# A change to a kernel

A Trainium2 kernel in raw Bass. Each change is traced through the code before it is run; then its result is given, and at the end why.

## The inputs

From the reference program:

~~~python
D_MODEL = 1024
BATCH = 1
SEQ = 1024
DEPTH = 2
DEC_BATCH = 8
DEC_SEQ = 8
PAST_LEN = 2048
PAGE_SIZE = 128
F32 = jnp.float32
N_EVEN = (DEPTH + 1) // 2
N_ODD = DEPTH // 2
GLA_HEADS = 4
GLA_DK = 64
GLA_DV = 128
GLA_GATE_RANK = 16
GLA_TAU = 16.0
GLA_CHUNK = 16
DSA_HEADS = 8
DSA_KV_HEADS = 2
DSA_GROUP = DSA_HEADS // DSA_KV_HEADS
HEAD_DIM = 64
IDX_HEADS = 8
IDX_DIM = 64
DSA_TOPK = 256
DSA_QBLOCK = 128
SWA_HEADS = 16
SWA_KV_HEADS = 4
SWA_GROUP = SWA_HEADS // SWA_KV_HEADS
WINDOW = 128
ROPE_THETA = 150000.0
D_FF = -(-8 * D_MODEL // (3 * 256)) * 256
ALPHA = (2.0 * DEPTH) ** 0.25
BETA = (8.0 * DEPTH) ** -0.25
LN_EPS = 1e-5
RMS_EPS = 1e-6
EVEN_COLS = (GLA_HEADS * GLA_DK, GLA_HEADS * GLA_DK, GLA_HEADS * GLA_DV, GLA_HEADS * GLA_DV, GLA_GATE_RANK,
             DSA_HEADS * HEAD_DIM, DSA_KV_HEADS * HEAD_DIM, DSA_KV_HEADS * HEAD_DIM,
             IDX_HEADS * IDX_DIM, IDX_DIM, IDX_HEADS)
EVEN_MIX = GLA_HEADS * GLA_DV + DSA_HEADS * HEAD_DIM
def setup_inputs(seed: int = 0) -> dict:
    key = jax.random.key(seed)
    ks = iter(jax.random.split(key, 32))
    nrm = lambda shape, scale: jax.random.normal(next(ks), shape, F32) * scale
    n_pages = PAST_LEN // PAGE_SIZE
    n_used = DEC_BATCH * n_pages
    n_pool = n_used + (n_used + 3) // 4
    perm = jax.random.permutation(next(ks), n_pool)
    page_table = perm[:n_used].reshape(DEC_BATCH, n_pages).astype(jnp.int32)
    return {
        "x_prompt": nrm((BATCH, SEQ, D_MODEL), 1.0),
        "x_sample": nrm((DEC_BATCH, DEC_SEQ, D_MODEL), 1.0),
        "cache_k": nrm((N_EVEN, n_pool, PAGE_SIZE, DSA_KV_HEADS, HEAD_DIM), 1.0),
        "cache_v": nrm((N_EVEN, n_pool, PAGE_SIZE, DSA_KV_HEADS, HEAD_DIM), 1.0),
        "cache_idx": nrm((N_EVEN, n_pool, PAGE_SIZE, IDX_DIM), 1.0),
        "state_gla": nrm((N_EVEN, DEC_BATCH, GLA_HEADS, GLA_DK, GLA_DV), 1.0),
        "state_swa_k": nrm((N_ODD, DEC_BATCH, WINDOW, SWA_KV_HEADS, HEAD_DIM), 1.0),
        "state_swa_v": nrm((N_ODD, DEC_BATCH, WINDOW, SWA_KV_HEADS, HEAD_DIM), 1.0),
        "page_table": page_table,
        "w_in_even": nrm((N_EVEN, D_MODEL, sum(EVEN_COLS)), D_MODEL ** -0.5),
        "gla_gate_w2": nrm((N_EVEN, GLA_GATE_RANK, GLA_HEADS * GLA_DK), GLA_GATE_RANK ** -0.5),
        "gla_gate_b": nrm((N_EVEN, GLA_HEADS * GLA_DK), 0.1),
        "gla_norm_g": 1.0 + nrm((N_EVEN, GLA_DV), 0.02),
        "w_out_even": nrm((N_EVEN, EVEN_MIX, D_MODEL), EVEN_MIX ** -0.5 * BETA),
        "w_in_odd": nrm((N_ODD, D_MODEL, sum(ODD_COLS)), D_MODEL ** -0.5),
        "swa_sinks": nrm((N_ODD, SWA_HEADS), 1.0),
        "w_out_odd": nrm((N_ODD, ODD_MIX, D_MODEL), ODD_MIX ** -0.5 * BETA),
        "ffn_w_gu": nrm((DEPTH, D_MODEL, 2 * D_FF), D_MODEL ** -0.5),
        "ffn_w_down": nrm((DEPTH, D_FF, D_MODEL), D_FF ** -0.5 * BETA),
        "ln_g": 1.0 + nrm((DEPTH, 2, D_MODEL), 0.02),
        "ln_b": nrm((DEPTH, 2, D_MODEL), 0.02),
    }
def setup_inputs(seed=0):
    import zlib
    import numpy as np
    out = dict(_drawn_inputs(seed))
    spreads = {}
    factors = {'gla_norm_g': 31.054,
     'swa_sinks': 8.0,
     'cache_k': 4.07,
     'cache_v': 3.288,
     'cache_idx': 3.466}
    for name, (base, spread) in spreads.items():
        noise = np.random.default_rng([zlib.crc32(name.encode()), seed]).standard_normal(out[name].shape)
        drawn = base * np.exp(spread * noise) if base else spread * noise
        out[name] = __import__('jax').numpy.asarray(drawn.astype(out[name].dtype))
    for name, factor in factors.items():
        out[name] = (out[name] * factor).astype(out[name].dtype)
    return out
~~~

## The kernel

This version passes the check below. Parts that the changes do not touch are left out, as marked.

~~~python
from contextlib import ExitStack
import math
import concourse.bass as bass
from concourse import mybir
ALU = mybir.AluOpType
ACT = mybir.ActivationFunctionType
AX_X = mybir.AxisListType.X
F32 = mybir.dt.float32
F32R = mybir.dt.float32r
BF16 = mybir.dt.bfloat16
I32 = mybir.dt.int32
U8 = mybir.dt.uint8
P = 128
D = 1024
KD = D // P
# ... lines 16 to 18 left out
NTOK = SEQ + NS
# ... lines 20 to 28 left out
D_FF = 2816
KF = D_FF // P
# ... lines 31 to 45 left out
def load_pages(eng, pages, n_pool, b, j0, j1, places, group=4):
# ... lines 47 to 53 left out
def bcast_rows(ap1d, n, parts=P):
# ... lines 55 to 88 left out
    w_v = A["w_in_even"][0].rearrange("(k p) n -> p k n", p=P)
# ... lines 90 to 108 left out
        sb = lambda n, s, d=F32: ctx.enter_context(nc.sbuf_tensor(f"ine_{n}", s, d))
        sem = lambda n: st.sem(f"ine_{n}")
        raws = [sb("w", [P, KD, NP])]
        w_hi, w_lo = sb("w_hi", [P, RING, NP], F32R), sb("w_lo", [P, RING, NP], F32R)
        x_hi, x_lo = sb("x_hi", [P, KD, NTOK], F32R), sb("x_lo", [P, KD, NTOK], F32R)
# ... lines 114 to 116 left out
        ps = ctx.enter_context(nc.psum_tensor("ine_ps", [P, 8, 512], F32))
        w_in, w_split_hi, w_split, block_done = [sem("w_in0"), sem("w_in1")], sem("w_split_hi"), sem("w_split"), sem("block_done")
# ... lines 119 to 161 left out
        def split_hi(act, c, k):
            g = KD * c + k
            if k == 0:
                act.wait_ge(w_in[side(c)], landed[c])
            if g >= RING:
                wait_block(act, g - RING)
            nc.scalar.copy(w_hi[:, g % RING, 0:width[c]], raw_of(c)[:, k, 0:width[c]]).then_inc(w_split_hi, 1)
        def split_lo(eng, subtract, c, k):
            g, n = KD * c + k, width[c]
            eng.wait_ge(w_split_hi, g + 1)
            subtract(w_lo[:, g % RING, 0:n], raw_of(c)[:, k, 0:n], w_hi[:, g % RING, 0:n].bitcast(F32), ALU.subtract).then_inc(w_split, 1)
# ... lines 173 to 300 left out
            def _(pool):
                pool.wait_ge(pin, 16)
                load_index(pool, 0, 0, PAGES, 1)
                pool.wait_ge(t_done, 2 * TILES)
                load_index(pool, 2, 0, PAGES, 1)
                wait_staged(pool)
                load_index(pool, 4, 0, PAGES, 1)
                pool.wait_ge(it_done, NQ)
                load_index(pool, 6, 0, PAGES, 1)
                pool.wait_ge(lst_done, 1)
                for f in range(2):
                    pool.dma_start(oth[NS * f:NS * f + NS, :], lst[NS * (1 - f):NS * (1 - f) + NS, :]).then_inc(oth_in, 16)
# ... lines 313 to 382 left out
            def x_part(t, j):
                i, h = j // 2, j % 2
                return t[:, 4 * h:4 * h + 4, i * P:i * P + rows(i)]
# ... lines 386 to 490 left out
        A_sb = gsb("A", [P, 2, 2, P])
# ... lines 492 to 505 left out
        silu_done, gate_done = gsem("silu_done"), gsem("gate_done")
# ... lines 507 to 911 left out
def dsa_out(nc, st, A, C, O, YTs, hT, bias_ahead):
# ... lines 913 to 916 left out
    T_GR, T_DQ, T_END = 0, 512, 1024
# ... lines 918 to 925 left out
        first, again = all_dots(S0 + 1, range(2)), all_dots(S0 + 1, range(2, 4))
# ... lines 927 to 975 left out
    with ExitStack() as ctx:
        sb = lambda n, s, d=F32: ctx.enter_context(nc.sbuf_tensor(f"dsa_{n}", s, d))
        sem = lambda n: st.sem(f"dsa_{n}")
# ... lines 979 to 986 left out
        IQ = sb("IQ", [P, RING_Q, 512])
        identb = sb("identb", [P, P], BF16)
        causal = sb("causal", [P, P])
        Pb, PT = sb("P", [P, 2, SEQ]), sb("PT", [P, 2, NT, P])
        mx, nm, sm, rs = sb("mx", [P, 2]), sb("nm", [P, 2]), sb("sm", [P, 2, NH]), sb("rs", [P, NH])
        wbuf, gb = sb("wo", [P, 2, KD, 512]), sb("gb", [P, 2, D])
        X, YT = sb("X", [P, RING_X, D]), sb("YT", [P, 2, KD, P])
        stats, mv, rstd = sb("stats", [P, NO, 12]), sb("mv", [P, NO, 2]), sb("rstd", [P, NO, 1])
        ps = ctx.enter_context(nc.psum_tensor("dsa_ps", [P, 8, 512], F32))
        gain_in = sem("gain_in")
        cin, w_in, x_in, saved = (sem("const_in"), [sem("w_in0"), sem("w_in1")], [sem(f"x_in{k}") for k in range(RING_X)],
                                  sem("x_saved"))
# ... lines 999 to 1022 left out
        with nc.Block() as block:
# ... lines 1024 to 1233 left out
            def _(act):
                def first_copy(u):
                    act.wait_ge(p7_done, pass_no[u] + 1)
                    b7, full = first_bank(u), first_bank(u).rearrange("p (a t) -> p a t", a=4)
# ... lines 1238 to 1244 left out
                def query_copy(name):
                    kind, s = name
                    act.wait_ge(t_done, number[name] + 1)
                    to = iqT[:, :, :] if kind == "iq" else qT[:, s % 2, :, :]
# ... lines 1249 to 1309 left out
                for n, (i, m) in enumerate(UNITS):
                    mine = unit_dots.get((i, m), [])
# ... lines 1312 to 1375 left out
            def _(dve):
# ... lines 1377 to 1405 left out
                def top_round(s, k):
                    t = BLOCK[s]
                    L = (t + 1) * P
                    if k == 0:
                        dve.wait_ge(dots_added, dot_no[("dots", t, 7, chunks(t) - 1)] + 1)
                        link(nc.vector.tensor_tensor(sc[:, L - P:L], sc[:, L - P:L], causal[:, :], ALU.add))
                    src = sc if k == 0 else wk
                    link(nc.vector.max(m8[:, :], src[:, 0:L]))
                    link(nc.vector.match_replace(wk[:, 0:L], m8[:, :], src[:, 0:L], TAKEN))
                    if k == 0:
                        dve.sem_inc(search_begun, 1)
                    if k == TOPK // 8 - 1:
                        nc.vector.tensor_scalar(bias[:, s % RING_B, 0:L], wk[:, 0:L], -2e38, NEG, ALU.is_ge, ALU.mult).then_inc(b_done, 1)
# ... lines 1419 to 1428 left out
                def scaled_outputs(i):
                    T = tile(i)
# ... lines 1431 to 1433 left out
                    for kv in range(2):
                        ins = nc.vector.tensor_tensor(
                            T[:, T_DQ + kv * 256:T_DQ + (kv + 1) * 256].rearrange("p (g d) -> p g d", g=4),
                            ps[:, 6, kv * 256:(kv + 1) * 256].rearrange("p (g d) -> p g d", g=4),
                            rs[:, kv::2].unsqueeze(2).to_broadcast([P, 4, HD]), ALU.mult)
                    ins.then_inc(y_done, 1)
                for h in range(2):
                    row_max(0, h)
# ... lines 1442 to 1451 stand in the diff
                    for s, k in mine[early:]:
                        top_round(s, k)
                    if m == 2:
# ... lines 1455 to 1468 left out
def dsa_sample(nc, st, A, C, O, Hs, XT, bias_ahead):
# ... lines 1470 to 1475 left out
    with ExitStack() as ctx:
        sb = lambda n, s, d=F32: ctx.enter_context(nc.sbuf_tensor(f"smp_{n}", s, d))
        sem = lambda n: st.sem(f"smp_{n}")
        pages = sb("pages", [1, NB * PAGES], I32)
        KI, IQ = sb("KI", [P, NT, W_KI]), sb("IQ", [P, AHEAD, 512])
# ... lines 1481 to 1489 left out
        Pb, PT = sb("P", [P, LK]), sb("PT", [P, PAGES + 1, P])
# ... lines 1491 to 1493 left out
        ps = ctx.enter_context(nc.psum_tensor("smp_ps", [P, 8, 512], F32))
# ... lines 1495 to 1516 left out
        def load(eng, b):
            if b >= 4:
                eng.wait_ge(kt_done, 4 * (b - 3))
            key_of = lambda j: Kp[:, b % 4, j, :].rearrange("p o c -> p (o c)")
            value_of = lambda j: Vp[:, b, j, :].rearrange("p o c -> p (o c)")
            load_pages(eng, pages, n_pool, b, 0, PAGES, [(A["cache_k"][0], key_of, k_in[b % 4]), (A["cache_v"][0], value_of, v_in[b])])
        with nc.Block() as block:
# ... lines 1524 to 1541 left out
            def _(pool):
                pool.wait_ge(pin, 16)
                for b in (1, 3, 5, 7):
                    load(pool, b)
                for p in range(NP_):
                    pool.wait_ge(y_done, p + 1)
                    for b2 in range(2):
                        pool.dma_start(bass.AP(scr_y.tensor, (2 * p + b2) * DEC_SEQ * 512, [[HD, 8], [512, DEC_SEQ], [1, HD]]),
                                       yq[64 * b2:64 * b2 + 64, p, :]).then_inc(y_out, 16)
                pool.wait_ge(y_out, 32 * NP_)
                pool.dma_start(Hs[0:NS, C_DQ:C_DQ + 512], scr_y).then_inc(y_in, 16)
                pool.wait_ge(y_in, 16)
# ... lines 1554 to 1694 left out
            def _(dve):
# ... lines 1696 to 1725 left out
                first = len([u for u in dots if u[0] == 0])
# ... lines 1727 to 1753 left out
class LayerNorm:
# ... lines 1755 to 1758 left out
        sb = lambda n, s: ctx.enter_context(nc.sbuf_tensor(f"{tag}_{n}", s, F32))
# ... lines 1760 to 1763 left out
    def load(self, eng):
        for k in range(2):
            eng.dma_start(self.gb[:, k, :], self.src[k]).then_inc(self.gb_in, 16)
    def dve_half_stats(self, i, h, link):
        link(self.nc.vector.bn_stats(self.stats[0:rows(i), i, 6 * h:6 * h + 6], self.X[0:rows(i), i, 512 * h:512 * h + 512]))
    def dve_center(self, dve, i, link):
        r, v, x = rows(i), self.nc.vector, self.X[0:rows(i), i, :]
        link(v.bn_aggr(self.mv[0:r, i, :], self.stats[0:r, i, :]))
        v.tensor_scalar(self.mv[0:r, i, 1:2], self.mv[0:r, i, 1:2], LN_EPS, None, ALU.add).then_inc(self.var_ready, 1)
        if i == 0:
            dve.wait_ge(self.gb_in, 32)
        v.scalar_tensor_tensor(out=x, in0=x, scalar=self.mv[0:r, i, 0:1], in1=self.gb[0:r, 0, :],
                               op0=ALU.subtract, op1=ALU.mult).then_inc(self.gained, 1)
# ... lines 1777 to 1787 left out
        dve.wait_ge(self.std_ready, i + 1)
        self.nc.vector.reciprocal(self.rstd[0:r, i, :], self.rstd[0:r, i, :]).then_inc(self.rstd_ready, 1)
    def pool(self, pool, i):
# ... lines 1791 to 1901 stand in the diff
    w_v = A["ffn_w_down"][l].rearrange("(k p) n -> p k n", p=P)
    order = [(c, k) for c in range(LAST - 1) for k in range(KF)]
    for k in range(KF):
        order += [(LAST - 1, k)] + ([(LAST, k - 1)] if k >= 1 else [])
    order.append((LAST, KF - 1))
    at = {ck: n for n, ck in enumerate(order)}
    groups = [(k0, min(k0 + AG, KF)) for k0 in range(0, KF, AG)]
    NG = len(groups)
    with ExitStack() as ctx:
        sb = lambda n, s, d=F32: ctx.enter_context(nc.sbuf_tensor(f"{tag}_{n}", s, d))
        sem = lambda n: st.sem(f"{tag}_{n}")
        X, raw = sb("X", [P, TILES, D]), sb("w", [P, RAW, NF])
        w_hi, w_lo = sb("w_hi", [P, KF, NF], F32R), sb("w_lo", [P, KF, NF], F32R)
        a_hi, a_lo = sb("a_hi", [P, 2, NTOK], F32R), sb("a_lo", [P, 2, NTOK], F32R)
        ps = ctx.enter_context(nc.psum_tensor(f"{tag}_ps", [P, 8, 512], F32))
        ln = LayerNorm(st, ctx, f"{tag}_ln", l, 1, X, A)
        w_in = [sem(f"w_in{q}") for q in range(RAW)]
        w_hi_done, w_split, a_hi_done, a_split = sem("w_hi_done"), sem("w_split"), sem("a_hi_done"), sem("a_split")
# ... lines 1920 to 1925 stand in the diff
            return ps[0:rows(i), (5, 0, 1)[i % 3], 0:NF]
        def wait_block(eng, c, k):
            if k == KF - 1:
                eng.wait_ge(bank_done, NB * (c + 1))
            else:
                eng.wait_ge(block_done, (KF - 1) * c + k + 1)
        def wait_a_slot(eng, n):
            if n >= KF * LAST + 2:
                eng.wait_ge(unit_done, n - 2 - KF * LAST + 1)
            elif n >= 2:
                wait_block(eng, (n - 2) // KF, (n - 2) % KF)
# ... lines 1937 to 1939 left out
        with nc.Block() as block:
            @block.sync
            def _(sp):
                for n, (c, k) in enumerate(order):
                    if n >= RAW:
                        sp.wait_ge(w_split, n - RAW + 1)
                    sp.dma_start(raw[:, n % RAW, :], w_v[:, k, NF * c:NF * c + NF]).then_inc(w_in[n % RAW], 16)
                    if n == RAW:
                        ln.load(sp)
                for i in range(TILES):
                    sp.wait_ge(ln.norm_done, i + 1)
                    sp.dma_start(y_out(i), X[0:rows(i), i, :]).then_inc(stored, 16)
                sp.wait_ge(stored, 16 * TILES)
# ... lines 1953 to 2002 left out
            def _(act):
                def w_part(c, k):
                    n = at[(c, k)]
                    act.wait_ge(w_in[n % RAW], 16 * (n // RAW + 1))
                    if c >= 1:
                        wait_block(act, c - 1, k)
                    nc.scalar.copy(w_hi[:, k, :], raw[:, n % RAW, :]).then_inc(w_hi_done, 1)
                def tile_split(i, g):
# ... lines 2011 to 2013 left out
                    nc.scalar.copy(tile_part(a_hi, n % 2, i, g), aT[:, k0:k1, i * P:i * P + rows(i)]).then_inc(a_hi_done, 1)
# ... lines 2015 to 2019 left out
                                       ps[:, 6 + j % 2, :].rearrange("p (k t) -> p k t", k=4)[:, :, 0:r]).then_inc(t_copied, 1)
                for c in range(LAST):
                    for k in range(KF):
# ... lines 2023 to 2028 stand in the diff
                for i in range(TILES):
                    for g in range(NG):
                        tile_split(i, g)
                        if i == 0 and g == 1:
                            w_part(LAST, KF - 1)
# ... lines 2034 to 2037 left out
                    if XT is not None and i >= 3:
# ... lines 2039 to 2042 left out
                if XT is not None:
                    for i in range(TILES - 3, TILES):
# ... lines 2045 to 2050 stand in the diff
                    ln.pool(pool, i)
            @block.vector
            def _(dve):
                link = chained(dve, dch)
                def add(c, i, src):
                    xs = X[0:rows(i), i, NF * c:NF * c + NF]
                    nc.vector.scalar_tensor_tensor(out=xs, in0=xs, scalar=ALPHA, in1=src, op0=ALU.mult,
                                                   op1=ALU.add).then_inc(added, 1)
                def w_part(c, k):
                    n = at[(c, k)]
                    dve.wait_ge(w_hi_done, n + 1)
                    nc.vector.tensor_tensor(w_lo[:, k, :], raw[:, n % RAW, :], w_hi[:, k, :].bitcast(F32),
                                            ALU.subtract).then_inc(w_split, 1)
                def tile_split(i, g):
# ... lines 2065 to 2067 left out
                    nc.vector.tensor_tensor(tile_part(a_lo, n % 2, i, g), aT[:, k0:k1, i * P:i * P + rows(i)],
                                            tile_part(a_hi, n % 2, i, g).bitcast(F32), ALU.subtract).then_inc(a_split, 1)
# ... lines 2070 to 2114 left out
def odd_in_projection(nc, st, C, w, XT, H):
# ... lines 2116 to 2120 left out
    w_v = w.rearrange("(k p) n -> p k n", p=P)
    with ExitStack() as ctx:
        sb = lambda n, s, d=F32, **kw: ctx.enter_context(nc.sbuf_tensor(f"{tag}_{n}", s, d, **kw))
        sem = lambda n: st.sem(f"{tag}_{n}")
        raw = sb("w", [P, KD, NP])
        w_hi, w_lo = sb("w_hi", [P, RING, NP], F32R), sb("w_lo", [P, RING, NP], F32R)
        x_hi, x_lo = sb("x_hi", [P, KD, NTOK], F32R), sb("x_lo", [P, KD, NTOK], F32R)
        cs, sn = sb("cos", [P, TILES, 32]), sb("sin", [P, TILES, 32])
        xc, xs = sb("xc", [P, TILES, 4, 2, 32]), sb("xs", [P, 2, 4, 2, 32])
        ps = ctx.enter_context(nc.psum_tensor(f"{tag}_ps", [P, 8, 512], F32))
        w_in, w_split_hi, w_split, block_done = sem("w_in"), sem("w_split_hi"), sem("w_split"), sem("block_done")
# ... lines 2132 to 2145 left out
            def _(sp):
                for c in range(NCH):
                    if c >= 1:
                        sp.wait_ge(w_split, KD * c)
                    for a, b, n in chunks[c]:
                        sp.dma_start(raw[:, :, a:a + n], w_v[:, :, b:b + n]).then_inc(w_in, 16)
                    if c == 0:
                        sp.dma_start(cs[:, :, :], C["cos"]).then_inc(cin, 16)
                        sp.dma_start(sn[:, :, :], C["sin"]).then_inc(cin, 16)
# ... lines 2155 to 2185 left out
            def _(act):
                for c in range(NCH):
                    for k in range(KD):
                        if c == 0:
                            nc.scalar.copy(x_hi[:, k, :], XT[:, k, :]).then_inc(x_split_hi, 1)
                        g = KD * c + k
                        if k == 0:
                            act.wait_ge(w_in, landed[c])
                        if g >= RING:
                            wait_block(act, g - RING)
                        nc.scalar.copy(w_hi[:, g % RING, :], raw[:, k, :]).then_inc(w_split_hi, 1)
                        if k == RING - 1 and c >= 1:
                            copy_out(act, nc.scalar.copy, 0, act_evac, c - 1)
                copy_out(act, nc.scalar.copy, 0, act_evac, NCH - 1)
# ... lines 2200 to 2246 left out
def swa_out(nc, st, A, C, O, H, YTs, hT):
# ... lines 2248 to 2271 left out
    with ExitStack() as ctx:
        sb = lambda n, s, d=F32: ctx.enter_context(nc.sbuf_tensor(f"odd_{n}", s, d))
        sem = lambda n: st.sem(f"odd_{n}")
        wbuf, gb = sb("w", [P, 2, KD, 512]), sb("gb", [P, 2, D])
        X = sb("X", [P, 4, D])
# ... lines 2277 to 2281 left out
        Pb, PT, YT = sb("P", [P, 2, 4, 2 * P]), sb("PT", [P, 2, 8, P]), sb("YT", [P, 2, KD, P])
        ps = ctx.enter_context(nc.psum_tensor("odd_ps", [P, 8, 512], F32))
        gain_in = sem("gain_in")
        cin, w_in, x_in, saved, stored = (sem("const_in"), [sem("w_in0"), sem("w_in1")], [sem(f"x_in{k}") for k in range(4)],
                                          sem("x_saved"), sem("stored"))
# ... lines 2287 to 2289 left out
        o_done, y_done, mm_done, added = sem("o"), sem("y"), sem("mm_done"), sem("added")
# ... lines 2291 to 2532 left out
            def _(pool):
                pool.wait_ge(gain_in, 32)
                for j in range(NO):
                    r = rows(out_tile[j])
                    pool.wait_ge(scaled, j + 1)
                    nc.gpsimd.tensor_tensor(X[0:r, j % 4, :], X[0:r, j % 4, :], gb[0:r, 1, :], ALU.add).then_inc(norm_done, 1)
# ... lines 2539 to 2629 left out
def swa_sample(nc, st, A, C, O, H, XT):
    NB, NK = DEC_BATCH, P + DEC_SEQ
    scr = nc.dram_tensor("scratch_ys", (NS, D), F32, kind="Internal").ap()
    T = H[:, NT, :]
    with ExitStack() as ctx:
        sb = lambda n, s, d=F32: ctx.enter_context(nc.sbuf_tensor(f"sws_{n}", s, d))
        sem = lambda n: st.sem(f"sws_{n}")
# ... lines 2637 to 2642 left out
        Pb, PT = sb("P", [P, NB, NK]), sb("PT", [P, NB, P])
        PTn = sb("PTn", [DEC_SEQ, NB, P])
        yq, Y = sb("yq", [P, NB, HD]), sb("Y", [NS, D])
        ps = ctx.enter_context(nc.psum_tensor("sws_ps", [P, 8, 512], F32))
# ... lines 2647 to 2653 left out
        with nc.Block() as block:
# ... lines 2655 to 2753 left out
            def _(dve):
# ... lines 2755 to 2766 left out
                nc.vector.tensor_scalar(es[:, :], nm[:, :], sink[:, 0:1], None, ALU.add).then_inc(m_done, 1)
# ... lines 2768 to 2773 left out
                for kv in range(4):
                    r, v = slice(32 * kv, 32 * kv + 32), kv % 2
                    ins = nc.vector.tensor_tensor(
                        yq[r, :, :], ps[r, 0:2, :].rearrange("p c (b d) -> p (c b) d", b=4)[:, :, v * HD:(v + 1) * HD],
                        rs[r, :].unsqueeze(2).to_broadcast([32, NB, HD]), ALU.mult)
                ins.then_inc(y_done, 1)
# ... lines 2780 to 2790 stand in the diff
    with ExitStack() as rest_of_a:
        rest_of_a.enter_context(nc.sbuf_tensor("aT0_rest", [P, KF - KD, NTOK], F32, side="right"))
        ffn_down(nc, st, A, 0, "ffn0d", aT, XT, y_out)
    st.end_phase()
    return XT, place
def rest(nc, st, A, C, O, hT, hs):
# ... lines 2797 to 2801 left out
    hs = ExitStack()
    with ExitStack() as mix:
        H = mix.enter_context(nc.sbuf_tensor("H1", [P, TILES, SCOLS], F32))
        odd_in_projection(nc, st, C, A["w_in_odd"][0], XT, H)
        place.close()
        hT = hs.enter_context(nc.sbuf_tensor("hT_odd", [P, KD, NTOK], F32, side="right"))
        YTs = mix.enter_context(nc.sbuf_tensor("YT_sample", [P, KD, NS], F32))
        swa_sample(nc, st, A, C, O, H, YTs)
        st.end_phase()
        swa_out(nc, st, A, C, O, H, YTs, hT)
# ... lines 2812 to 2822 stand in the diff
class State:
    def __init__(self, nc, ctx):
        self.nc, self.ctx = nc, ctx
# ... lines 2826 to 2831 stand in the diff
        self.phase_sems.append(s)
        return s
    def end_phase(self):
# ... lines 2835 to 2837 left out
    def sbuf(self, name, shape, dt=F32):
        return self.ctx.enter_context(self.nc.sbuf_tensor(name, shape, dt))
def build(nc, A, C, O):
    with ExitStack() as ctx:
        st = State(nc, ctx)
        st.ident = st.sbuf("ident", [P, P])
# ... lines 2844 to 2846 left out
            def _(sp):
                sp.dma_start(st.ident[:, :], C["ident"]).then_inc(s_c, 16)
                sp.wait_ge(s_c, 16)
# ... lines 2850 to 2854 left out
        with ExitStack() as mix:
            Hs = mix.enter_context(nc.sbuf_tensor("Hs", [P, C_END], F32))
            with ExitStack() as mixp:
                H = mixp.enter_context(nc.sbuf_tensor("H", [P, NT, C_DK], F32))
# ... lines 2859 to 2864 left out
        hs = ExitStack()
        hT = hs.enter_context(nc.sbuf_tensor("hT_even", [P, KD, NTOK], F32))
# ... lines 2867 to 2876 left out
def shape_constants():
# ... lines 2878 to 2892 left out
    sp = np.zeros((64, 4, 128), np.float32)
# ... lines 2894 to 2903 left out
    a, k2 = np.arange(128)[:, None], np.arange(256)[None, :]
# ... lines 2905 to 2913 left out
def kernel(**inputs):
# ... lines 2915 to 2919 left out
    arrays, A, C, O = {}, {}, {}, []
    for name in _INS:
        a = _np.ascontiguousarray(inputs[name])
        arrays[f"in_{name}_dram"] = a
        A[name] = nc.dram_tensor(f"in_{name}_dram", a.shape, _mybir.dt.from_np(a.dtype), kind="ExternalInput").ap()
# ... lines 2925 to 2933 left out
~~~

## The check

Each version is built for the chip and then run in the instruction-level simulator with its race detector on. The run must end, and the outputs must be finite and agree with the reference within bounds. A version can fail by a data race, a semaphore race, a deadlock, NaN or inf, wrong values, a read of memory that it has not written, or a refusal by the build. The simulator fills memory that was never written with NaN and refuses most reads of bytes that still belong to an earlier tile. The race detector takes semaphore waits and drains, with what follows from them, as order. Queue order serves between TensorE's matmuls and transposes, except in the row-tile case below; on another engine it does not order a compute instruction's write after an earlier compute instruction's read, whatever the distance. It also counts as data races, when nothing orders them, two engines on one PSUM bank and 32-partition quadrant, reads included; two matmuls from different row tiles of one tiling mode into one bank and quadrant; and two Pool instructions in which different Q7 cores both read or both write the same 16 partitions, the cores being counted from each operand's start partition. A wait on an engine's compute instruction covers its earlier compute instructions. Most reads of SBUF or PSUM bytes last written under another tensor's name are refused, padding included.

## Change 1, to the kernel above

~~~diff
--- before.py
+++ after.py
@@ -1442,10 +1442,10 @@
                 for n, (i, m) in enumerate(UNITS):
                     mine = searches.get((i, m), [])
                     early = len(mine) // 2
+                    for s, k in mine[:early]:
+                        top_round(s, k)
                     if m == 0 and i >= 1:
                         scaled_outputs(i - 1)
-                    for s, k in mine[:early]:
-                        top_round(s, k)
                     if n + 1 < len(UNITS):
                         for h in range(2):
                             row_max(UNITS[n + 1][0], 2 * UNITS[n + 1][1] + h)
@@ -1791,111 +1791,275 @@
         r, x = rows(i), self.X[0:rows(i), i, :]
         pool.wait_ge(self.scaled, i + 1)
         self.nc.gpsimd.tensor_tensor(x, x, self.gb[0:r, 1, :], ALU.add).then_inc(self.norm_done, 1)
-TOKC = [(0, 384), (384, 384), (768, 320)]
 NF = 256
-def ffn_up(nc, st, w, tag, h_hi, h_lo, aT, hT):
+HALF_T = NTOK // 2
+TOK2 = HALF_T // 2
+KH = KD // 2
+def ffn_up(nc, st, w, tag, q, side):
+    S_B11, S_B21, S_T1, S_T2, S_T3, S_T4, S_B22 = range(7)
+    X_A11, X_A12, X_S1, X_S2, X_S3, X_A22, X_S4 = range(7)
     w_v = w.rearrange("(k p) n -> p k n", p=P)
     with ExitStack() as ctx:
         sem = lambda n: st.sem(f"{tag}_{n}")
-        raw = ctx.enter_context(nc.sbuf_tensor(f"{tag}_raw", [P, 2, KD, P], F32))
-        w_hi = ctx.enter_context(nc.sbuf_tensor(f"{tag}_whi", [P, 2, KD, P], F32R))
-        w_lo = ctx.enter_context(nc.sbuf_tensor(f"{tag}_wlo", [P, 2, KD, P], F32R))
-        sg = ctx.enter_context(nc.sbuf_tensor(f"{tag}_sg", [P, 3, 384], F32))
-        ps = ctx.enter_context(nc.psum_tensor(f"{tag}_ps", [P, 3, 2, 512], F32))
-        w_in, w_split_hi, w_split = ([sem(f"{n}{k}") for k in range(2)] for n in ("w_in", "w_split_hi", "w_split"))
-        mm_done = [sem("gate_done"), sem("up_done")]
-        silu_done, prod_done = sem("silu_done"), sem("prod_done")
-        h_hi_done, h_split = sem("h_hi_done"), sem("h_split")
+        sb = lambda n, s, d=F32: ctx.enter_context(nc.sbuf_tensor(f"{tag}_{n}", s, d, side=side))
+        def plain_and_low():
+            shapes = (("q", [P, KD, NTOK]), ("e", [P, 3, KH, HALF_T]), ("wlo", [P, 2, 7, KH, P]))
+            with ExitStack() as plain:
+                full = [plain.enter_context(nc.sbuf_tensor(f"{tag}_{n}_full", d, F32, side=side)) for n, d in shapes]
+            return full, [sb(n, d, F32R) for n, d in shapes]
+        (_, e, w_t), (q_lo, e_lo, w_lo) = plain_and_low()
+        x_hi = sb("x_hi", [P, 7, KH, HALF_T], F32R)
+        raw = sb("raw", [P, 2, 2, KD, P])
+        w_hi = sb("whi", [P, 2, 7, KH, P], F32R)
+        x1, u2, u3, sg2 = sb("x1", [P, HALF_T]), sb("u2", [P, 2, HALF_T]), sb("u3", [P, 2, HALF_T]), sb("sg2", [P, HALF_T])
+        ps = ctx.enter_context(nc.psum_tensor(f"{tag}_ps", [P, 6, 512], F32))
+        w_in, a_out = [sem(f"w_in{k}") for k in range(2)], [sem(f"a_out{k}") for k in range(2)]
+        t_made, hi_done, lo_done, mm_done = sem("t_made"), sem("whi_done"), sem("wlo_done"), sem("product_done")
+        copied, gate1, gate2 = sem("copied"), sem("gate1_done"), sem("gate2_done")
+        sum1, sum2, sum3, prod1, prod2 = (sem(n) for n in ("sum1_done", "sum2_done", "sum3_done", "prod1_done", "prod2_done"))
+        xhi_done, xlo_done = [sem(f"xhi{o}") for o in range(7)], [sem(f"xlo{o}") for o in range(7)]
+        s1_made, s2_made, s3_made, s4_made = (sem(n) for n in ("s1_made", "s2_made", "s3_made", "s4_made"))
+        top, bottom = slice(0, HALF_T), slice(HALF_T, NTOK)
+        a11, a12 = (lambda k: q[:, k, top]), (lambda k: q[:, KH + k, top])
+        a21, a22 = (lambda k: q[:, k, bottom]), (lambda k: q[:, KH + k, bottom])
+        full = {X_A11: a11, X_A12: a12, X_S1: lambda k: e[:, 2, k, :], X_S2: a11, X_S3: a21, X_A22: a22, X_S4: a12}
+        low = {X_A11: lambda k: e_lo[:, 0, k, :], X_A12: lambda k: e_lo[:, 1, k, :], X_S1: lambda k: e_lo[:, 2, k, :],
+               X_S2: lambda k: q_lo[:, k, top], X_S3: lambda k: q_lo[:, k, bottom], X_A22: lambda k: q_lo[:, KH + k, bottom],
+               X_S4: lambda k: q_lo[:, KH + k, top]}
+        A_BANK, B_BANK, C_BANK = 0, 2, 4
+        PRODUCTS = [(S_B11, X_A11, A_BANK), (S_B21, X_A12, C_BANK), (S_T1, X_S1, B_BANK), (S_T2, X_S2, A_BANK),
+                    (S_T3, X_S3, A_BANK), (S_T4, X_A22, A_BANK), (S_B22, X_S4, B_BANK)]
+        hs = lambda h: slice(TOK2 * h, TOK2 * h + TOK2)
+        def weight(j, s):
+            b = j % 2
+            if s == S_B11:
+                return raw[:, b, 0, 0:KH, :]
+            if s == S_B21:
+                return raw[:, b, 0, KH:KD, :]
+            if s == S_B22:
+                return raw[:, b, 1, KH:KD, :]
+            return w_t[:, b, s, :, :]
+        def product_end(j, s, h):
+            return 14 * j + 2 * s + h + 1
+        def t_sums(j):
+            b = j % 2
+            b11, b21, b12, b22 = raw[:, b, 0, 0:KH, :], raw[:, b, 0, KH:KD, :], raw[:, b, 1, 0:KH, :], raw[:, b, 1, KH:KD, :]
+            T = lambda s: w_t[:, b, s, :, :]
+            return [(T(S_T1), b12, b11), (T(S_T2), b22, T(S_T1)), (T(S_T3), b22, b12), (T(S_T4), b21, T(S_T2))]
+        def make_t_sums(eng, op, j):
+            eng.wait_ge(w_in[j % 2], 32 * (j // 2 + 1))
+            for n, (out, x, y) in enumerate(t_sums(j)):
+                if j >= 2:
+                    eng.wait_ge(mm_done, product_end(j - 2, S_T1 + n, 1))
+                if n == 1 or n == 3:
+                    eng.wait_ge(t_made, 4 * j + n - (n == 3))
+                op.tensor_tensor(out, x, y, ALU.subtract).then_inc(t_made, 1)
         with nc.Block() as block:
             @block.sync
             def _(sp):
-                def load(ff, k2):
-                    sp.dma_start(raw[:, k2, :, :], w_v[:, :, bass.ds(ff * P + k2 * D_FF, P)]).then_inc(w_in[k2], 16)
-                load(0, 0)
-                load(0, 1)
-                with sp.Fori(1, KF) as ff:
-                    for k2 in range(2):
-                        sp.wait_ge(w_split[k2], ff)
-                        load(ff, k2)
+                def load(j):
+                    for g in range(2):
+                        sp.dma_start(raw[:, j % 2, g, :, :],
+                                     w_v[:, :, g * D_FF + j * P:g * D_FF + j * P + P]).then_inc(w_in[j % 2], 16)
+                load(0)
+                load(1)
+                for j in range(KF):
+                    if j + 2 < KF:
+                        sp.wait_ge(lo_done, 7 * (j + 1))
+                        load(j + 2)
+                    sp.wait_ge(prod2, 2 * (j + 1))
+                    sp.dma_start(st.a_dram[j, :, HALF_T:NTOK], u3[:, j % 2, :]).then_inc(a_out[j % 2], 16)
+                    sp.wait_ge(prod1, 2 * (j + 1))
+                    sp.dma_start(st.a_dram[j, :, 0:HALF_T], u2[:, j % 2, :]).then_inc(a_out[j % 2], 16)
+                for b in range(2):
+                    sp.wait_ge(a_out[b], 32 * (KF // 2))
             @block.tensor
             def _(pe):
-                def body(ff, first):
-                    for k2 in range(2):
-                        pe.wait_ge(w_split[k2], ff + 1)
-                        for t, (t0, n) in enumerate(TOKC):
-                            if not first:
-                                pe.wait_ge((silu_done, prod_done)[k2], ff * 3 + (t - 2))
-                            for k in range(KD):
-                                if first and k2 == 0:
-                                    pe.wait_ge(h_split, KD * t + k + 1)
-                                parts = ((w_hi, h_hi), (w_hi, h_lo), (w_lo, h_hi))
-                                for j, (wp, hp) in enumerate(parts):
-                                    last = nc.tensor.matmul(ps[:, t, k2, 0:n], wp[:, k2, k, :], hp[:, k, t0:t0 + n],
-                                                            start=(k == 0 and j == 0), stop=(k == KD - 1 and j == 2))
-                            last.then_inc(mm_done[k2], 1)
-                body(0, True)
-                with pe.Fori(1, KF) as ff:
-                    body(ff, False)
+                for j in range(KF):
+                    for s, x, bank in PRODUCTS:
+                        pe.wait_ge(lo_done, 7 * j + s + 1)
+                        for h in range(2):
+                            if s == S_T2:
+                                pe.wait_ge(copied, 6 * j + h + 1)
+                            elif s == S_T3:
+                                pe.wait_ge(copied, 6 * j + 2 + h + 1)
+                            elif s == S_T4:
+                                pe.wait_ge(copied, 6 * j + 4 + h + 1)
+                            elif s == S_B22:
+                                pe.wait_ge(sum2, 2 * j + h + 1)
+                            elif j >= 1 and s == S_B11:
+                                pe.wait_ge(gate2, 2 * (j - 1) + h + 1)
+                            elif j >= 1 and s == S_B21:
+                                pe.wait_ge(sum1, 2 * (j - 1) + h + 1)
+                            elif j >= 1 and s == S_T1:
+                                pe.wait_ge(sum3, 2 * (j - 1) + h + 1)
+                            begins = s in (S_B11, S_B21, S_T1)
+                            for k in range(KH):
+                                if j == 0 and h == 0:
+                                    pe.wait_ge(xlo_done[x], k + 1)
+                                wh, wl = w_hi[:, j % 2, s, k, :], w_lo[:, j % 2, s, k, :]
+                                xh, xl = x_hi[:, x, k, hs(h)], low[x](k)[:, hs(h)]
+                                for n, (wp, xp) in enumerate(((wh, xh), (wh, xl), (wl, xh))):
+                                    last = nc.tensor.matmul(ps[:, bank + h, 0:TOK2], wp, xp, start=(begins and k == 0 and n == 0),
+                                                            stop=(k == KH - 1 and n == 2), skip_group_check=True)
+                            last.then_inc(mm_done, 1)
             @block.scalar
             def _(act):
-                def split_hi(ff, k2, first):
-                    act.wait_ge(w_in[k2], ff * 16 + 16)
-                    if not first:
-                        act.wait_ge(mm_done[k2], ff * 3)
-                    nc.scalar.copy(w_hi[:, k2, :, :], raw[:, k2, :, :]).then_inc(w_split_hi[k2], 1)
-                def body(ff, first, last):
-                    for t, (t0, n) in enumerate(TOKC):
-                        act.wait_ge(mm_done[0], ff * 3 + (t + 1))
-                        if not first:
-                            act.wait_ge(prod_done, ff * 3 + (t - 2))
-                        nc.scalar.activation(sg[:, t, 0:n], ps[:, t, 0, 0:n], ACT.Silu).then_inc(silu_done, 1)
-                    if not last:
-                        split_hi(ff + 1, 0, False)
-                        split_hi(ff + 1, 1, False)
-                def h_part(t):
-                    t0, n = TOKC[t]
-                    for k in range(KD):
-                        nc.scalar.copy(h_hi[:, k, t0:t0 + n], hT[:, k, t0:t0 + n]).then_inc(h_hi_done, 1)
-                split_hi(0, 0, True)
-                h_part(0)
-                split_hi(0, 1, True)
-                h_part(1)
-                h_part(2)
-                body(0, True, False)
-                with act.Fori(1, KF - 1) as ff:
-                    body(ff, False, False)
-                body(KF - 1, False, True)
+                def w_part(j, s):
+                    act.wait_ge(w_in[j % 2], 32 * (j // 2 + 1))
+                    if j >= 2:
+                        act.wait_ge(mm_done, product_end(j - 2, s, 1))
+                    if S_T1 <= s <= S_T4:
+                        act.wait_ge(t_made, 4 * j + s - S_T1 + 1)
+                    nc.scalar.copy(w_hi[:, j % 2, s, :, :], weight(j, s)).then_inc(hi_done, 1)
+                def x_part(x, made=None):
+                    for k in range(KH):
+                        if made is not None:
+                            act.wait_ge(made, k + 1)
+                        nc.scalar.copy(x_hi[:, x, k, :], full[x](k)).then_inc(xhi_done[x], 1)
+                def take(j, s, to):
+                    for h in range(2):
+                        act.wait_ge(mm_done, product_end(j, s, h))
+                        nc.scalar.copy(to[:, hs(h)], ps[:, A_BANK + h, 0:TOK2]).then_inc(copied, 1)
+                def gate_one(j):
+                    for h in range(2):
+                        act.wait_ge(sum1, 2 * j + h + 1)
+                        nc.scalar.activation(x1[:, hs(h)], x1[:, hs(h)], ACT.Silu).then_inc(gate1, 1)
+                def gate_two(j):
+                    if j >= 1:
+                        act.wait_ge(prod2, 2 * j)
+                    for h in range(2):
+                        act.wait_ge(mm_done, product_end(j, S_T4, h))
+                        nc.scalar.activation(sg2[:, hs(h)], ps[:, A_BANK + h, 0:TOK2], ACT.Silu).then_inc(gate2, 1)
+                w_part(0, S_B11)
+                x_part(X_A11)
+                w_part(0, S_B21)
+                x_part(X_A12)
+                w_part(0, S_T1)
+                x_part(X_S1, s1_made)
+                w_part(0, S_T2)
+                x_part(X_S2, s2_made)
+                w_part(0, S_T3)
+                x_part(X_S3, s3_made)
+                x_part(X_A22)
+                w_part(0, S_T4)
+                w_part(0, S_B22)
+                for j in range(KF):
+                    more = j + 1 < KF
+                    if j >= 1:
+                        act.wait_ge(prod1, 2 * j)
+                    take(j, S_B11, x1)
+                    if more:
+                        w_part(j + 1, S_B11)
+                        w_part(j + 1, S_B21)
+                    gate_one(j)
+                    if more:
+                        w_part(j + 1, S_T1)
+                        w_part(j + 1, S_T2)
+                    if j >= 2:
+                        act.wait_ge(a_out[j % 2], 32 * (j // 2))
+                    take(j, S_T2, u2[:, j % 2, :])
+                    if j == 0:
+                        x_part(X_S4, s4_made)
+                    if more:
+                        w_part(j + 1, S_T3)
+                    take(j, S_T3, u3[:, j % 2, :])
+                    if more:
+                        w_part(j + 1, S_T4)
+                        w_part(j + 1, S_B22)
+                    gate_two(j)
+            @block.gpsimd
+            def _(pool):
+                for k in range(KH):
+                    nc.gpsimd.tensor_tensor(full[X_S1](k), a21(k), a22(k), ALU.add).then_inc(s1_made, 1)
+                    pool.wait_ge(s1_made, k + 1)
+                    nc.gpsimd.tensor_tensor(full[X_S3](k), a11(k), a21(k), ALU.subtract).then_inc(s3_made, 1)
+                for k in range(KH):
+                    pool.wait_ge(xhi_done[X_A22], k + 1)
+                    nc.gpsimd.tensor_tensor(low[X_A22](k), a22(k), x_hi[:, X_A22, k, :].bitcast(F32),
+                                            ALU.subtract).then_inc(xlo_done[X_A22], 1)
+                for j in range(KF):
+                    if j + 1 < KF:
+                        make_t_sums(pool, nc.gpsimd, j + 1)
+                    for h in range(2):
+                        pool.wait_ge(gate2, 2 * j + h + 1)
+                        pool.wait_ge(sum2, 2 * j + h + 1)
+                        nc.gpsimd.tensor_tensor(u3[:, j % 2, hs(h)], u3[:, j % 2, hs(h)], sg2[:, hs(h)], ALU.mult).then_inc(prod2, 1)
+                    for h in range(2):
+                        pool.wait_ge(gate1, 2 * j + h + 1)
+                        pool.wait_ge(sum3, 2 * j + h + 1)
+                        nc.gpsimd.tensor_tensor(u2[:, j % 2, hs(h)], u2[:, j % 2, hs(h)], x1[:, hs(h)], ALU.mult).then_inc(prod1, 1)
+                pool.wait_ge(prod1, 2 * KF)
             @block.vector
             def _(dve):
-                def split_lo(ff, k2):
-                    dve.wait_ge(w_split_hi[k2], ff + 1)
-                    nc.vector.tensor_tensor(w_lo[:, k2, :, :], raw[:, k2, :, :], w_hi[:, k2, :, :].bitcast(F32),
-                                            ALU.subtract).then_inc(w_split[k2], 1)
-                def body(ff, last):
-                    if not last:
-                        split_lo(ff + 1, 0)
-                    for t, (t0, n) in enumerate(TOKC):
-                        dve.wait_ge(silu_done, ff * 3 + (t + 1))
-                        dve.wait_ge(mm_done[1], ff * 3 + (t + 1))
-                        nc.vector.tensor_tensor(aT[:, bass.ds(ff, 1), t0:t0 + n].rearrange("p o n -> p (o n)"),
-                                                sg[:, t, 0:n], ps[:, t, 1, 0:n], ALU.mult).then_inc(prod_done, 1)
-                    if not last:
-                        split_lo(ff + 1, 1)
-                def h_part(t):
-                    t0, n = TOKC[t]
-                    for k in range(KD):
-                        dve.wait_ge(h_hi_done, KD * t + k + 1)
-                        nc.vector.tensor_tensor(h_lo[:, k, t0:t0 + n], hT[:, k, t0:t0 + n], h_hi[:, k, t0:t0 + n].bitcast(F32),
-                                                ALU.subtract).then_inc(h_split, 1)
-                split_lo(0, 0)
-                h_part(0)
-                split_lo(0, 1)
-                h_part(1)
-                h_part(2)
-                with dve.Fori(0, KF - 1) as ff:
-                    body(ff, False)
-                body(KF - 1, True)
-                dve.wait_ge(prod_done, 3 * KF)
+                def w_part(j, s):
+                    dve.wait_ge(hi_done, 7 * j + s + 1)
+                    if s == S_T1 or s == S_T2:
+                        dve.wait_ge(t_made, 4 * j + (2 if s == S_T1 else 4))
+                    nc.vector.tensor_tensor(w_lo[:, j % 2, s, :, :], weight(j, s),
+                                            w_hi[:, j % 2, s, :, :].bitcast(F32), ALU.subtract).then_inc(lo_done, 1)
+                def x_part(x, after=None):
+                    for k in range(KH):
+                        dve.wait_ge(xhi_done[x], k + 1)
+                        if after is not None:
+                            dve.wait_ge(after, k + 1)
+                        nc.vector.tensor_tensor(low[x](k), full[x](k), x_hi[:, x, k, :].bitcast(F32),
+                                                ALU.subtract).then_inc(xlo_done[x], 1)
+                def first_sums(j):
+                    for h in range(2):
+                        dve.wait_ge(copied, 6 * j + h + 1)
+                        dve.wait_ge(mm_done, product_end(j, S_B21, h))
+                        nc.vector.tensor_tensor(x1[:, hs(h)], x1[:, hs(h)], ps[:, C_BANK + h, 0:TOK2], ALU.add).then_inc(sum1, 1)
+                def second_sums(j):
+                    for h in range(2):
+                        dve.wait_ge(copied, 6 * j + 4 + h + 1)
+                        u = u3[:, j % 2, hs(h)]
+                        nc.vector.tensor_tensor(u, u, ps[:, B_BANK + h, 0:TOK2], ALU.add).then_inc(sum2, 1)
+                def third_sums(j):
+                    for h in range(2):
+                        dve.wait_ge(mm_done, product_end(j, S_B22, h))
+                        u = u2[:, j % 2, hs(h)]
+                        nc.vector.tensor_tensor(u, u, ps[:, B_BANK + h, 0:TOK2], ALU.add).then_inc(sum3, 1)
+                w_part(0, S_B11)
+                x_part(X_A11)
+                w_part(0, S_B21)
+                x_part(X_A12)
+                make_t_sums(dve, nc.vector, 0)
+                for k in range(KH):
+                    dve.wait_ge(s3_made, k + 1)
+                    dve.wait_ge(xlo_done[X_A11], k + 1)
+                    nc.vector.tensor_tensor(full[X_S2](k), full[X_S1](k), a11(k), ALU.subtract).then_inc(s2_made, 1)
+                w_part(0, S_T1)
+                x_part(X_S1, s2_made)
+                first_sums(0)
+                for k in range(KH):
+                    dve.wait_ge(s2_made, k + 1)
+                    dve.wait_ge(xlo_done[X_A12], k + 1)
+                    nc.vector.tensor_tensor(full[X_S4](k), a12(k), full[X_S2](k), ALU.subtract).then_inc(s4_made, 1)
+                w_part(0, S_T2)
+                x_part(X_S2, s4_made)
+                w_part(0, S_T3)
+                x_part(X_S3)
+                w_part(0, S_T4)
+                w_part(0, S_B22)
+                x_part(X_S4)
+                for j in range(KF):
+                    more = j + 1 < KF
+                    if more:
+                        w_part(j + 1, S_B11)
+                        w_part(j + 1, S_B21)
+                    if j >= 1:
+                        first_sums(j)
+                    if more:
+                        w_part(j + 1, S_T1)
+                        w_part(j + 1, S_T2)
+                        w_part(j + 1, S_T3)
+                    second_sums(j)
+                    if more:
+                        w_part(j + 1, S_T4)
+                        w_part(j + 1, S_B22)
+                    third_sums(j)
+                dve.wait_ge(sum3, 2 * KF)
 def ffn_down(nc, st, A, l, tag, aT, XT, y_out, place=None):
     NCH, NB, RAW, AG = D // NF, (TILES + 1) // 2, 8, 8
     LAST = NCH - 1
@@ -1920,6 +2084,7 @@
         block_done, bank_done, unit_done = sem("block_done"), sem("bank_done"), sem("unit_done")
         added, t_done, t_copied, dch = sem("added"), sem("transposed"), sem("copied"), sem("dve_step")
         stored, x_in = sem("stored"), sem("x_in")
+        a_in = [sem(f"a_in{k}") for k in range(KF)]
         def acc(i):
             return ps[0:rows(i), i // 2, (i % 2) * NF:(i % 2 + 1) * NF]
         def last_acc(i):
@@ -2023,6 +2188,8 @@
                         n = KF * c + k
                         w_part(c, k)
                         wait_a_slot(act, n)
+                        if c == 0:
+                            act.wait_ge(a_in[k], 16)
                         nc.scalar.copy(a_hi[:, n % 2, :], aT[:, k, :]).then_inc(a_hi_done, 1)
                         if c == LAST - 1 and k >= 1:
                             w_part(LAST, k - 1)
@@ -2045,6 +2212,8 @@
                         copy_t(i)
             @block.gpsimd
             def _(pool):
+                for k in range(KF):
+                    pool.dma_start(aT[:, k, :], st.a_dram[k]).then_inc(a_in[k], 16)
                 pool.dma_start(X[:, 0:NT, :], st.x_dram[0:SEQ, :].rearrange("(i p) c -> p i c", p=P)).then_inc(x_in, 16)
                 pool.dma_start(X[0:NS, NT, :], st.x_dram[SEQ:NTOK, :]).then_inc(x_in, 16)
                 for i in range(TILES):
@@ -2780,11 +2949,8 @@
 def even_end(nc, st, A, hT, hs, y_out):
     at = ExitStack()
     hs.close()
-    h_lo = hs.enter_context(nc.sbuf_tensor("h0_lo", [P, KD, NTOK], F32R))
-    h_hi = hs.enter_context(nc.sbuf_tensor("h0_hi", [P, KD, NTOK], F32R))
+    ffn_up(nc, st, A["ffn_w_gu"][0], "ffn0u", hT, "left")
     aT = at.enter_context(nc.sbuf_tensor("aT0", [P, KF, NTOK], F32, side="right"))
-    ffn_up(nc, st, A["ffn_w_gu"][0], "ffn0u", h_hi, h_lo, aT, hT)
-    hs.close()
     at.close()
     place = ExitStack()
     XT = place.enter_context(nc.sbuf_tensor("XT_odd", [P, KD, NTOK], F32, side="right"))
@@ -2812,11 +2978,8 @@
         st.end_phase()
     at = ExitStack()
     hs.close()
-    h_lo = hs.enter_context(nc.sbuf_tensor("h1_lo", [P, KD, NTOK], F32R, side="right"))
-    h_hi = hs.enter_context(nc.sbuf_tensor("h1_hi", [P, KD, NTOK], F32R, side="right"))
+    ffn_up(nc, st, A["ffn_w_gu"][1], "ffn1u", hT, "right")
     aT = at.enter_context(nc.sbuf_tensor("aT1", [P, KF, NTOK], F32))
-    ffn_up(nc, st, A["ffn_w_gu"][1], "ffn1u", h_hi, h_lo, aT, hT)
-    hs.close()
     ffn_down(nc, st, A, 1, "ffn1d", aT, None, y_rows)
     at.close()
     st.end_phase()
@@ -2826,6 +2989,7 @@
         self.x_dram = nc.dram_tensor("scratch_x", (NTOK, D), F32, kind="Internal").ap()
         self.h_dram = nc.dram_tensor("scratch_h", (SEQ, C_END - C_GR), F32, kind="Internal").ap()
         self.bias_dram = nc.dram_tensor("scratch_bias", (P, LH), BF16, kind="Internal").ap()
+        self.a_dram = nc.dram_tensor("scratch_a", (KF, P, NTOK), F32, kind="Internal").ap()
         self.phase_sems = []
     def sem(self, name):
         s = self.nc.alloc_semaphore(name=name)
~~~

### Trace

1. Hunks in order.
- `dsa_out`, vector queue: `top_round` for `mine[:early]` moves ahead of `scaled_outputs(i - 1)`; touches `sc`, `wk`, `m8`, `bias`, PSUM bank 6, `y_done`.
- `ffn_up` becomes a seven-product scheme: `q` (hT), `e`, `w_t`, low parts over them, `x_hi`, `raw`, `w_hi`, `x1`, `u2`, `u3`, `sg2`, six banks, about 34 semaphores; results go to `a_dram`.
- `ffn_down`: 22 semaphores `a_in`, an ACT wait at c == 0, and 22 Pool loads into `aT`.
- `even_end`, `rest`: `h_hi`/`h_lo` vanish; `aT` is allocated after `ffn_up`.
- `State`: `a_dram` of shape (22, 128, 1088).

2. Algebra. S1 = A21+A22, S2 = S1−A11, S3 = A11−A21, S4 = A12−S2; T1 = B12−B11, T2 = B22−T1, T3 = B22−B12, T4 = B21−T2. Bank A holds P1 (copied to `x1`), then +S2T2 (to `u2`), then +S3T3 (to `u3`), then +A22T4, which is the gate for bottom tokens. `x1` plus A12B21 is the top gate. `u3` plus S1T1 is the bottom up value. Bank B then adds S4B22, and `u2` plus bank B is the top up value. All four agree with the direct product, with T4's sign reversed consistently.

3. Space, in bytes per partition, NTOK = 1088. q 34816, e 26112, wlo 28672, x_hi 60928, raw 16384, w_hi 28672, x1 2176, u2 4352, u3 4352, sg2 2176: 208640. With `ident` 512 it is 209152, against the Trainium skill's 224 − 16, about 208 KiB. About 3,700 remain. Whatever else lives at that point in the even half is left out; a [P, KD, 64] leftover of 2048 would still fit.

4. Aliases. `q_full`, `e_full`, `wlo_full` are allocated in order, freed together, and the F32R trio with equal sizes follows in the same order, so addresses match. `hs.close()` precedes, so `q` lies on hT, as `h_lo` did. Is anything read under a wrong name? S1 is written and read as `e`; its low part is written as `e_lo` and read so by PE. T values are written and read as `w_t`, and their low parts as `w_lo`. S2, S3, S4 go through `q`. Each name is written before it is read.

5. In-place operands. S2 overwrites A11 after `s3_made` (Pool read A11) and `xlo_done[X_A11]`. S3 overwrites A21 after Pool's own `s1_made` wait. S4 overwrites A12 after `xlo_done[X_A12]`. S1's low part waits `s2_made`, S2's waits `s4_made`. A22's low part comes after `s1_made` and `xhi_done[X_A22]`. No read is left unordered.

6. T sums, b = j % 2. For n = 1 the wait is 4j+1, and for n = 3 it is 4j+2, which is T2 complete. Low T1 waits 4j+2 and low T2 waits 4j+4. Reuse at j = 2 waits `product_end(0, S_T1+n, 1)`: 6, 8, 10, 12, the ends of those products. Correct.

7. `t_made` has two producers: DVE for j = 0 and Pool from j = 1. Can Pool's first increment mix with DVE's fourth? Pool first waits all `xhi_done[X_A22]`; ACT reaches that part only after `x_part(X_S2, s2_made)`, and DVE makes S2 after its four T sums. A wait on an engine's compute instruction covers its earlier compute instructions, so all four precede. No semaphore race.

8. Weight ring. `w_in[j % 2]` gets 32 per j; `load(2)` waits `lo_done` 7, which follows every reader of j = 0 through `hi_done` and `t_made`. `w_hi` for j = 2 waits the matching product of j = 0. `lo_done` and `hi_done` are raised in order B11, B21, T1, T2, T3, T4, B22, the order PE counts.

9. PSUM. Each h has its own bank: A 0/1, B 2/3, C 4/5. 272 fp32 is 1088 bytes, under 2 KiB. Trip j = 0: T2 waits `copied` 1/2, T3 3/4, T4 5/6, B22 `sum2` 1/2. Trip j = 1: B11 waits `gate2` 1/2, B21 `sum1` 1/2, T1 `sum3` 1/2. Last j = 21 has the same form. `second_sums` waits `copied`, whose ACT copy waited for T3, later than T1. Start flags fall only on B11, B21, T1, each in its own bank, so later products accumulate as the Trainium skill's flag rules state. No two engines meet in a bank.

10. Result buffers. `x1` waits `prod1` 2j; `sg2` waits `prod2` 2j; `u2`/`u3` wait `a_out[j % 2]` at 32·(j//2), two stores per j. `third_sums` on `u2` is ordered after the ACT copy by the earlier `copied` wait. Final waits are 352 each, 11 trips of 32. Pool's products touch SBUF only.

11. Deadlock at start. `first_sums(0)` sits in DVE's prologue and needs `copied` 1, which ACT gives after its prologue. That prologue asks DVE only for T sums and S2, both before `first_sums(0)`. ACT's `x_part(X_S4)` comes after `take(0, S_T2)`, which needs low T2 and low S2; DVE makes those just after S4, without S4's high part. `take(0, S_T3)` follows, while DVE waits for S4's high parts, issued before it. Closed.

12. Steady trip j = 5. ACT splits weights 6, loaded by SP in its trip 4 after stores of trip 3, which need `prod1` 8. DVE's low parts for 6 follow ACT's high parts in matching order, and `gate_one(5)` needs only B11 and B21 split before `first_sums(5)`. Pool makes T of 6 before the products of 5. No cycle appears.

13. `ffn_down`. Pool's DMA k raises `a_in[k]` to 16; ACT waits it at c == 0 before its first read of `aT[:, k, :]`. DVE's low part lines are partly left out; in the earlier scheme they read ACT's high part. SP has waited both `a_out` before the block ends, so `a_dram` is written. Names agree: written and read as `aT`.

14. The `dsa_out` reorder. Top rounds now stand before `y_done` of tile i−1. Could `dots_added` depend on `y_done`? The PE order and the lists `searches` and `unit_dots` are left out, so this stays undecided; the moved rounds share no printed buffer with bank 6, `rs` or `T`. `link` chains only DVE's own steps.

15. Weighing. No printed line gives a fault. The remaining risks are a hidden cycle in the `dsa_out` reorder, then the about 3,700 bytes of room. The riskiest new access is the in-place S2 over A11, closed by `dve.wait_ge(s3_made, k + 1)` and `dve.wait_ge(xlo_done[X_A11], k + 1)`. The forecast is a pass.

Verdict before the run: it passes the check (chance of passing: 77 in 100).

### Result

The version passed the check. It also gave the right result on a Trainium2 chip.

## Why change 1 passed

A near version read memory that it had not written, or went out of bounds:

~~~text
RuntimeError: Attempt to read data for sbuf tensor ffn0u_q_full (id: 116) accessed memory that's potentially conflicting with
  - hT_even (line 3030, 
~~~

From that version to this one:

~~~diff
--- before.py
+++ after.py
@@ -1796,5 +1796,5 @@
 TOK2 = HALF_T // 2
 KH = KD // 2
-def ffn_up(nc, st, w, tag, side):
+def ffn_up(nc, st, w, tag, q, side):
     S_B11, S_B21, S_T1, S_T2, S_T3, S_T4, S_B22 = range(7)
     X_A11, X_A12, X_S1, X_S2, X_S3, X_A22, X_S4 = range(7)
@@ -1808,5 +1808,5 @@
                 full = [plain.enter_context(nc.sbuf_tensor(f"{tag}_{n}_full", d, F32, side=side)) for n, d in shapes]
             return full, [sb(n, d, F32R) for n, d in shapes]
-        (q, e, w_t), (q_lo, e_lo, w_lo) = plain_and_low()
+        (_, e, w_t), (q_lo, e_lo, w_lo) = plain_and_low()
         x_hi = sb("x_hi", [P, 7, KH, HALF_T], F32R)
         raw = sb("raw", [P, 2, 2, KD, P])
@@ -2950,5 +2950,5 @@
     at = ExitStack()
     hs.close()
-    ffn_up(nc, st, A["ffn_w_gu"][0], "ffn0u", "left")
+    ffn_up(nc, st, A["ffn_w_gu"][0], "ffn0u", hT, "left")
     aT = at.enter_context(nc.sbuf_tensor("aT0", [P, KF, NTOK], F32, side="right"))
     at.close()
@@ -2979,5 +2979,5 @@
     at = ExitStack()
     hs.close()
-    ffn_up(nc, st, A["ffn_w_gu"][1], "ffn1u", "right")
+    ffn_up(nc, st, A["ffn_w_gu"][1], "ffn1u", hT, "right")
     aT = at.enter_context(nc.sbuf_tensor("aT1", [P, KF, NTOK], F32))
     ffn_down(nc, st, A, 1, "ffn1d", aT, None, y_rows)
~~~

The delicate place is the input's name. `plain_and_low` allocates `q_full`, `e_full` and `wlo_full`, frees them together, then allocates F32R tensors of the same sizes, so each pair is meant to share bytes. For `e` and `w_t` the plain names are safe, because `ffn_up` writes S1 and the T sums under them before reading them.

The input differs: its bytes were written in the earlier phase under `hT_even`. The passing version discards the first plain handle with `(_, e, w_t), (q_lo, e_lo, w_lo) = plain_and_low()` and reads `a11`, `a12`, `a21`, `a22` through the parameter `q`, passed as `hT`.

The near version bound `q` to the new `q_full` handle. Its first read of A11 or its neighbours was then a read of `ffn0u_q_full` over bytes last written by `hT_even`, and the message names exactly that pair. The rule is the check's: most reads of bytes last written under another tensor's name are refused. Both versions intend the same addresses, so the difference is the name.

The low parts of the input blocks and their sums are written and read as `q_lo` or `e_lo`, and S2, S3, S4 through `q`, so no later access crosses names.

The trace in hindsight. The forecast was right. Step 4 decided it: each name is written before it is read, with `q` as hT. Step 14's open doubt, the moved `top_round` against `scaled_outputs`, rested on left-out lines, as did step 3's view of what else is live and step 13's of the DVE reads of `aT`; the pass settles all three for the simulator. Step 4's overlap of `q` with hT rests on the allocator, and the message supports it. Recounted: 208640 + 512 = 209152, leaving about 3,700 of about 212,800; `product_end` 6, 8, 10, 12; 32·11 = 352.

To carry over. When a change re-allocates a live buffer's bytes under a new name, check for every first read that the handle used is the one the bytes were last written under.
